# A change to a kernel

A Trainium2 kernel in Tile. Each change is traced through the code before it is run; then its result is given, and at the end why.

## The inputs

From the reference program:

~~~python
D_MODEL = 2048
BATCH = 1
SEQ = 256
DEPTH = 1
D_SSM = D_MODEL // 2
D_ATTN = D_MODEL // 2
D_MIX = D_SSM + D_ATTN
SSM_GROUP = 16
N_SSM_GROUPS = D_SSM // SSM_GROUP
SSM_STATE = 64
DT_MIN = 1e-3
DT_MAX = 1e-1
HEAD_DIM = 128
N_HEADS = D_ATTN // HEAD_DIM
N_KV = 2
HPG = N_HEADS // N_KV
CMP_LEN = 32
CMP_STRIDE = 16
CMP_HIDDEN = 256
SLC_LEN = 64
SLC_TOPK = 16
WINDOW = 512
Q_BLOCK = 128
N_BRANCH = 3
N_BUCKETS = 32
MAX_DISTANCE = 1024
PEER_HEADS = 8
PEER_NKEYS = 128
PEER_EXPERTS = PEER_NKEYS * PEER_NKEYS
PEER_DKEY = 256
PEER_TOPK = 16
PEER_CHUNK = 128
KV_COLS = N_BRANCH * 2 * N_KV * HEAD_DIM
GATE_COLS = N_BRANCH * N_HEADS
D_IN = D_SSM + D_ATTN + KV_COLS + GATE_COLS
N_ADA = 6
EPS = 1e-6
NEG = -1e30
FORCED = 1e6
_first_inputs = first_inputs
_narrow_inputs = first_inputs
CHUNK = 64
D_A = 768
K_A = 31
POOL_WINDOWS = (2, 4, 8, 16)
N_POOL_GROUPS = 4
POOL_GROUP = 128
D_B = N_POOL_GROUPS * POOL_GROUP
D_C = 768
K_C = 3
D_IN_2 = 2 * D_A + D_B + 3 * D_C
def setup_inputs(seed=0):
    out = dict(first_inputs(seed))
    for name, value in second_inputs(seed + 1).items():
        if name != "x":
            out[name + "_2"] = value
    return out
def setup_inputs(seed=0):
    import zlib
    import numpy as np
    out = dict(_drawn_inputs(seed))
    spreads = {}
    factors = {}
    for name, (base, spread) in spreads.items():
        noise = np.random.default_rng([zlib.crc32(name.encode()), seed]).standard_normal(out[name].shape)
        drawn = base * np.exp(spread * noise) if base else spread * noise
        out[name] = __import__('jax').numpy.asarray(drawn.astype(out[name].dtype))
    for name, factor in factors.items():
        out[name] = (out[name] * factor).astype(out[name].dtype)
    return out
~~~

## The kernel

This version passes the check below. Parts that the changes do not touch are left out, as marked.

~~~python
from collections import deque
from contextlib import ExitStack
import concourse.bass as bass
from concourse import mybir
F32 = mybir.dt.float32
F32R = mybir.dt.float32r
BF16 = mybir.dt.bfloat16
I32 = mybir.dt.int32
U32 = mybir.dt.uint32
AF = mybir.ActivationFunctionType
OP = mybir.AluOpType
AX = mybir.AxisListType
PSUM = bass.MemoryType.PSUM
DRAM = bass.MemoryType.DRAM
L = 256
D = 2048
KD = 16
EPS = 1e-6
NEG = -1e30
LOG2E = 1.4426950408889634
LN2_HI = 0.693359375
LN2_LO = -2.12194440e-4
MAGIC = 12582912.0
GE = 8
PE_ADA = [4, 5, 6, 7, 0, 1, 2, 3, 8, 9, 10, 11]
DVE_ADA = list(range(48, 96))
NRAW, NW, NADR, NGT = 4, 3, 2, 18
GATE_COST = 3.6
SLOW = ([1] * 9, [0] * 4, [0] * 6 + [1] * 2, [2] * 4, [1] * 16)
PEER_PUMP, MIX_PUMP = (2.6, 3.6, 3.6), (1.8, 1.8, 2.0, 1.8)
VEC = {}
_at = 0
for _name, _n in (
    ("b_ada", 96), ("norm1", 16), ("norm2", 16), ("beta", 16), ("b_glu", 8), ("final", 16),
    ("g_mix", 16), ("b_gate", 48), ("b_glu2", 12), ("w_dw_a", 186), ("b_dw_a", 6), ("ln_g", 6),
    ("ln_b", 6), ("pool_scale", 4), ("w_dw_c", 18), ("g_mlp", 16), ("g_final", 16),
    ("pe_k", 32), ("pe_v", 32), ("ssm_d", 32),
):
    VEC[_name] = (_at, _n)
    _at += _n
NVEC = _at
CON = {}
_at = 0
for _name, _n in (
    ("ident", 128), ("iota", 128), ("valid", 30), ("decay", 64), ("invcnt", 64), ("rows32", 32),
    ("spread", 128), ("shift", 512), ("flip", 128), ("onehot", 384), ("fan", 256),
):
    CON[_name] = (_at, _n)
    _at += _n
NCON, NCON2 = CON["spread"][0], CON["flip"][0]
def program(tc, I, out):
    nc = tc.nc
    V, S, G, T = nc.vector, nc.scalar, nc.gpsimd, nc.tensor
    with ExitStack() as top:
        body(top, tc, nc, V, S, G, T, I, out)
def body(top, tc, nc, V, S, G, T, I, out):
    def pool(name, space=None, stack=top):
        kw = {} if space is None else {"space": space}
        if space != DRAM:
            kw["reuse_waits"] = "tile"
        return stack.enter_context(tc.tile_pool(name=name, bufs=1, **kw))
    cp = pool("cp")
    wp = pool("wp")
    hp = pool("hp")
    start_stack = ExitStack()
    banks = [start_stack.enter_context(tc.tile_pool(name="ps0", bufs=1, space=PSUM, reuse_waits="tile"))]
    dr = pool("dr", DRAM)
    uid = [0]
    def tl(p, shape, dt=F32, tag=None, bufs=1):
        uid[0] += 1
        return p.tile(shape, dt, name=f"{tag}_{uid[0]}", tag=tag, bufs=bufs)
    def mm_bank():
        return tl(banks[0], [128, 512], F32, "mm", 3)
    def aux_bank():
        return tl(banks[0], [128, 512], F32, "aux", 3 if len(banks) > 1 else 2)
    def acc_bank():
        return tl(banks[0], [128, 512], F32, "acc", 2)
    par = tl(cp, [128, 3, 32], F32, "par")
    nc.sync.dma_start(par, I["ssm_par"])
    con = tl(cp, [128, NCON], F32, "con")
    nc.sync.dma_start(con, I["con"][:, :NCON])
    vec = tl(cp, [128, NVEC], F32, "vec")
    nc.sync.dma_start(vec, I["vec"])
    def C(name):
        a, n = CON[name]
        return con[:, a:a + n]
    def VC(name):
        a, n = VEC[name]
        return vec[:, a:a + n]
    ident = C("ident")
    ones = tl(cp, [128, 128], F32, "ones")
    V.memset(ones, 1.0)
    todo = deque()
    fill = deque()
    purse = [0.0]
    slow = deque()
    def pump(us=2.8, nslow=1):
        if fill:
            fill.popleft()()
        purse[0] = min(purse[0] + us, 6.0)
        while todo and purse[0] > 0:
            cost, fn = todo.popleft()
            with tc.issue_after(last_split[0]):
                fn()
            purse[0] -= cost
        for _ in range(nslow):
            if slow:
                slow.popleft()()
    def flush(queue):
        while queue:
            fn = queue.popleft()
            (fn[1] if queue is todo else fn)()
    last_load, last_split = [None], [None]
    def ins_of(i):
        return getattr(i, "ins", i)
    def load_behind(dst, src):
        if last_load[0] is None:
            nc.sync.dma_start(dst, src)
        else:
            with tc.issue_after(ins_of(last_load[0])):
                nc.sync.dma_start(dst, src)
    def load_half(src):
        r = tl(wp, [128, 1024], F32, "raw", NRAW)
        last_load[0] = nc.sync.dma_start(r, src)
        wh = tl(wp, [128, 1024], F32R, "wh", NW)
        wl = tl(wp, [128, 1024], F32R, "wl", NW)
        S.activation(wh, r, AF.Copy)
        last_split[0] = ins_of(V.tensor_tensor(wl, r, wh.bitcast(F32), op=OP.subtract))
        return wh, wl
    def load_w(src):
        return [load_half(src[:, i * 1024:(i + 1) * 1024]) for i in range(2)]
    adp = [None]
    def big_raw():
        return tl(adp[0][0], [128, 2048], F32, "adr", adp[0][1])
    def block(halves, b):
        wh, wl = halves[b // 8]
        o = (b % 8) * 128
        return wh[:, o:o + 128], wl[:, o:o + 128]
    def mm3(p, w, x, st, sp):
        T.matmul(p, w[0], x[0], start=st, stop=False)
        T.matmul(p, w[0], x[1], start=False, stop=False)
        T.matmul(p, w[1], x[0], start=False, stop=sp)
    class Pair:
        def __init__(self, p, n, tag, bufs):
            self.h = [tl(p, [128, 8, L], F32R, tag, bufs) for _ in range((n + 7) // 8)]
            self.l = [tl(p, [128, 8, L], F32R, tag, bufs) for _ in range((n + 7) // 8)]
        def __getitem__(self, k):
            return self.h[k // 8][:, k % 8], self.l[k // 8][:, k % 8]
    def split(dst, src, eng=None):
        S.activation(dst[0], src, AF.Copy)
        V.tensor_tensor(dst[1], src, dst[0].bitcast(F32), op=OP.subtract)
    def gemm_tile(halves, blocks, x, ks=None):
        p = mm_bank()[:, :L]
        ks = list(range(len(blocks))) if ks is None else ks
        for i, (b, k) in enumerate(zip(blocks, ks)):
            mm3(p, block(halves, b), x[k], i == 0, i == len(blocks) - 1)
        return p
    def row_sum(acc):
        p = aux_bank()[:, :L]
        T.matmul(p, ones, acc, start=True, stop=True)
        return p
    def token_sum(acc):
        p = aux_bank()[:, :2]
        for i in range(2):
            T.matmul(p[:, i:i + 1], acc[:, 128 * i:128 * i + 128], ones[:, 0:1], start=True, stop=True)
        return p
    def small():
        return tl(cp, [128, 2], F32, "nsm", 12)
    def rsqrt_tok(m):
        y, t = small(), small()
        S.activation(y, m, AF.Sqrt)
        V.reciprocal(y, y)
        V.tensor_tensor(t, y, y, op=OP.mult)
        V.tensor_tensor(t, t, m, op=OP.mult)
        V.tensor_scalar(t, t, -0.5, 1.5, op0=OP.mult, op1=OP.add)
        V.tensor_tensor(y, y, t, op=OP.mult)
        return y
    def rstd_tok(p, n):
        m = small()
        V.tensor_scalar(m, p, 1.0 / n, EPS, op0=OP.mult, op1=OP.add)
        return rsqrt_tok(m)
    def spread_tok(y, turned=False):
        dg = tl(cp, [128, 2, 128], F32, "diag", 1)
        V.tensor_tensor(dg, ident.unsqueeze(1).to_broadcast([128, 2, 128]), y.unsqueeze(2).to_broadcast([128, 2, 128]),
                        op=OP.mult)
        p = aux_bank()[:, :L]
        T.matmul(p.rearrange("p (c j) -> p j c", j=4) if turned else p, ones, dg.rearrange("p i t -> p (i t)"),
                 start=True, stop=True)
        r = tl(cp, [128, L], F32, "nrm", 3)
        S.activation(r, p, AF.Copy)
        return r
    def rstd_of(acc, n, turned=False):
        return spread_tok(rstd_tok(token_sum(acc), n), turned)
    class SumSq:
        def __init__(self, scp):
            self.acc = tl(scp, [128, L], F32, "ssq", 2)
            self.scp = scp
            self.n = 0
        def add(self, src, scale=1.0, eng=V):
            if self.n == 0:
                S.activation(self.acc, src, AF.Square, scale=scale)
            else:
                t = tl(self.scp, [128, L], F32, "sqt", 2)
                S.activation(t, src, AF.Square, scale=scale)
                eng.tensor_tensor(self.acc, self.acc, t, op=OP.add)
            self.n += 1
    def scaled_pair(dst, src, gain, rstd, shift, scp):
        t = tl(scp, [128, L], F32, "hft", 2)
        V.scalar_tensor_tensor(t, src, gain, rstd, op0=OP.mult, op1=OP.mult)
        S.activation(dst[0], t, AF.Identity, bias=shift)
        V.scalar_tensor_tensor(dst[1], t, shift, dst[0].bitcast(F32), op0=OP.add, op1=OP.subtract)
    def gained(dst, src, gain):
        S.activation(dst[0], src, AF.Copy, scale=gain)
        V.scalar_tensor_tensor(dst[1], src, gain, dst[0].bitcast(F32), op0=OP.mult, op1=OP.subtract)
    b1 = ExitStack()
# ... lines 216 to 219 left out
    def xtile():
        return tl(cp, [128, 8, L], F32, "b8", 3)
    craw = tl(cp, [128, 16], F32, "craw")
    nc.sync.dma_start(craw, I["c_fm"])
    csig = tl(cp, [128, 16], F32, "csig")
    S.activation(csig, craw, AF.Sigmoid)
# ... lines 226 to 230 left out
    def early_raw():
        n = turn[0] = turn[0] + 1
        if n % 4 == 3:
            return [xtile().rearrange("p a b -> p (a b)")]
        if n % 4 == 0:
            return [tl(kp, [128, 1024], F32, "t4", 2) for _ in range(2)]
        return [big_raw()]
    def ada_parts(b, early=False):
# ... lines 239 to 257 left out
        return [lambda c=c: part(c) for c in range(4)]
    def ada_block(b, early=True):
        for fn in ada_parts(b, early):
            fn()
    def cb_make():
        cb = xtile().rearrange("p a b -> p (a b)")
        nc.sync.dma_start(cb, I["c"].to_broadcast([128, D]))
        sg = big_raw()
        S.activation(sg, cb, AF.Sigmoid)
        V.tensor_tensor(cb, cb, sg, op=OP.mult)
        return cb
    def ada_tile(j):
        raw = big_raw()
        load_behind(raw, I["w_ada_dve"][DVE_ADA.index(j)])
        V.scalar_tensor_tensor(raw, raw, 1.0, cb, op0=OP.mult, op1=OP.mult, accum_out=ada[:, j:j + 1])
    xs = [xtile() for _ in range(2)]
# ... lines 274 to 303 left out
        for i, (wh, wl) in enumerate(halves):
# ... lines 305 to 322 left out
    def smx(n, dt=F32):
        return tl(sp_, [128, n], dt, f"sm{n}", {32: 24, 64: 8, 96: 16}[n])
    def sm():
        return smx(32)
    lr, li, ld = par[:, 0], par[:, 1], par[:, 2]
    def tt(o, a, b, op):
        V.tensor_tensor(o, a, b, op=op)
        return o
    def expo(x, n_=32):
        def sm(dt=F32):
            return smx(n_, dt)
        t = sm()
        V.tensor_scalar(t, x, -87.0, 88.0, op0=OP.max, op1=OP.min)
        n = sm()
        V.tensor_scalar(n, t, LOG2E, MAGIC, op0=OP.mult, op1=OP.add)
# ... lines 338 to 345 left out
        V.tensor_scalar(n, n, 127.0, 8388608.0, op0=OP.add, op1=OP.mult)
        ni = sm(I32)
        V.tensor_copy(ni, n)
        V.scalar_tensor_tensor(q, q, 1.0, ni.bitcast(F32), op0=OP.add, op1=OP.mult)
        return q
    def sincos(x, n_):
        def sm(dt=F32):
            return smx(n_, dt)
        n = sm()
        V.tensor_scalar(n, x, 0.6366197723675814, MAGIC, op0=OP.mult, op1=OP.add)
# ... lines 356 to 363 left out
        V.tensor_single_scalar(q1, q, 1, op=OP.bitwise_and)
        q2 = sm(I32)
        V.tensor_scalar(q2, q, 1, 1, op0=OP.arith_shift_right, op1=OP.bitwise_and)
        qx = sm(I32)
        V.tensor_tensor(qx, q1, q2, op=OP.bitwise_xor)
# ... lines 369 to 374 left out
        V.scalar_tensor_tensor(s, s, 1.0, r, op0=OP.add, op1=OP.mult)
# ... lines 376 to 380 left out
        V.tensor_scalar(c, c, 1.0, None, op0=OP.add)
# ... lines 382 to 395 left out
    def cmul(ore, oim, are, aim, bre, bim, t1, t2, minus=None, eng=V):
        eng.tensor_tensor(t1, are, bre, op=OP.mult)
        eng.tensor_tensor(t2, aim, bim, op=OP.mult)
        eng.tensor_tensor(ore, t1, t2, op=OP.subtract)
        eng.tensor_tensor(t1, are if minus is None else minus, bim, op=OP.mult)
        eng.tensor_tensor(t2, aim, bre, op=OP.mult)
        eng.tensor_tensor(oim, t1, t2, op=OP.add if minus is None else OP.subtract)
    def ssm_params():
# ... lines 404 to 445 left out
        for lev in range(2):
            P_ = ph[:, lev]
# ... lines 448 to 487 left out
        pw = aux_bank().rearrange("p (r x) -> p r x", r=2)
# ... lines 489 to 491 left out
        def a_(r):
            return apow[:, r, :, q0:q0 + 4].rearrange("p k i -> p i k").unsqueeze(3).to_broadcast([128, 4, 5, 16])
        def c_(r):
            return cst[:, r].unsqueeze(2).to_broadcast([128, 4, 5, 16])
# ... lines 496 to 498 left out
        def w_(r):
            return wt[:, 3, r, q0:q0 + 4].unsqueeze(2).to_broadcast([128, 4, 16])
# ... lines 501 to 508 left out
    FULL = list(range(16))
# ... lines 510 to 513 left out
    def t1k():
        return tl(sp_, [128, L], F32, "t1", 9)
    def by_row(d, q):
        return d[q].rearrange("j h i c -> (h i) j c")
    def ssm_store_u(t, p):
        u = t1k().rearrange("p (j c) -> p j c", j=4)
        S.activation(u, p.rearrange("p (c j) -> p j c", j=4), AF.Copy)
        for q in range(2):
            nc.scalar.dma_start(by_row(udr[t], q), u[64 * q:64 * q + 64])
        nc.gpsimd.dma_start(bias[:, t], udr[t].rearrange("q j h i c -> (q j h) (i c)"))
# ... lines 524 to 552 left out
        def ph_(lev, r):
            p = ph[:, lev, r, q0:q0 + 4]
            return (p.unsqueeze(2) if lev == 0 else p.unsqueeze(3)).to_broadcast([128, 4, 8, 8])
        def v8(x):
            return x.rearrange("p (i a b) -> p i a b", i=4, a=8)
# ... lines 558 to 573 left out
        st = sts[t % len(sts)]
        def c63(x):
            return x.rearrange("p (i c) -> p i c", i=4)[:, :, 0:63]
# ... lines 577 to 587 left out
        up, kop, cop, st = mid.pop(t)
        py = aux_bank()[:, :L].rearrange("p (i c) -> p i c", i=4)
# ... lines 590 to 650 left out
    def compress(s):
        got = {}
        def part(c):
# ... lines 654 to 687 left out
            else:
                q = aux_bank()[:, :256].rearrange("p (g d) -> p g d", g=2)
                for g in range(2):
                    for m in range(2):
                        T.matmul(q[:, g], hid[:, m, 128 * g:128 * g + 128], w2[:, 1, m], start=(m == 0), stop=(m == 1))
                S.activation(vc, q, AF.Copy)
        return [lambda c=c: part(c) for c in range(4)]
    fill.extend(compress(0) + compress(1))
    gate = tl(ap_, [128, 2, 32], F32, "gate")
    p = aux_bank()[:, :64].rearrange("p (i g) -> p i g", i=2)
    for i in range(2):
        T.transpose(p[:, i], gsig[:, i * 128:(i + 1) * 128], ident[:32, :32])
    V.tensor_copy(gate, p)
    def relative():
        rb = tl(ap_, [33, 8], F32, "rb")
        V.memset(rb, NEG)
        nc.sync.dma_start(rb[0:32], I["rel_bias"])
        p = aux_bank()[:8, :384]
        T.matmul(p, rb, con2[:33, 128:512], start=True, stop=True)
        rv = tl(ap_, [8, 384], F32, "rv")
        V.tensor_copy(rv, p)
        rdr = tl(dr, [8, 384], F32, "rdr")
        nc.sync.dma_start(rdr, rv)
        for hh in range(8):
            hk = tl(ap_, [128, L], F32, "t1", 8)
            nc.sync.dma_start(hk, bass.AP(tensor=rdr.tensor, offset=rdr.offset + hh * 384, ap=[[1, 128], [1, L]]))
            p = aux_bank()[:, :L]
            T.matmul(p, con2[:, 0:128], hk, start=True, stop=True)
            S.activation(bias[:, hh], p, AF.Copy)
    vsw = tl(ap_, [128, 2, 512], F32, "vsw")
    for f in range(4):
        vt = tl(ap_, [128, L], F32, "t1", 8)
        S.activation(vt, gemm_tile(load_w(win[17 + f]), FULL, h1), AF.Copy)
        p = aux_bank()[:, :L].rearrange("p (i d) -> p i d", i=2)
        for i in range(2):
            T.transpose(p[:, i], vt[:, 128 * i:128 * i + 128], ident)
# ... lines 724 to 730 left out
    def q_tile(f):
        qy[f] = tl(ap_, [128, L], F32, "qy", 11)
        S.activation(qy[f], gemm_tile(load_w(win[9 + f]), FULL, h1), AF.Copy, scale=128.0 ** -0.5)
        pump(0, SLOW[2][f])
    def compressed(g):
        p2 = aux_bank()[:, :256].rearrange("p (i t) -> p i t", i=2)
        for i in range(2):
            nk = 7 if i == 0 else 15
            p = aux_bank()[:, :64].rearrange("p (h n) -> p h n", h=4)
            for hd in range(4):
                T.matmul(p[:, hd, :15], qy[4 * g + hd][:, i * 128:(i + 1) * 128], kc[:, g, 0:15], start=True, stop=True)
            lc = tl(ap_, [128, 4, 16], F32, "lc", 2)
            lv = lc[:, :, :nk]
            V.tensor_tensor(lv, p[:, :, :nk], bias[:, 4 * g:4 * g + 4, 31 + 128 * (1 - i):256:16], op=OP.add)
            mx = tl(ap_, [128, 4], F32, "mx8", 4)
            V.tensor_reduce(mx, lv, axis=AX.X, op=OP.max)
            V.tensor_tensor(lv, lv, mx.unsqueeze(2).to_broadcast([128, 4, nk]), op=OP.subtract)
            S.activation(lv, lv, AF.Exp)
            sm4 = tl(ap_, [128, 4], F32, "mx8", 4)
# ... lines 750 to 753 left out
            G.memset(pc, 0.0)
            V.tensor_tensor(lv, lv, C("valid")[:, 15 * i:15 * i + nk].unsqueeze(1).to_broadcast([128, 4, nk]), op=OP.mult)
            V.tensor_tensor(pc[:, :, :nk], lv, sm4.unsqueeze(2).to_broadcast([128, 4, nk]), op=OP.mult)
            T.transpose(p2[:, i], pc.rearrange("p h n -> p (h n)"), ident)
        S.activation(ptc[:, g].rearrange("p (i t) -> p i t", i=2), p2, AF.Copy)
# ... lines 759 to 761 left out
    def attend_a(hd):
        soft[hd] = []
        for i in range(2):
            n = 128 * (i + 1)
            p = aux_bank()[:, :2 * n].rearrange("p (b s) -> p b s", b=2)
            T.matmul(p, qy[hd][:, i * 128:(i + 1) * 128], ksw[:, hd // 4, :, :n], start=True, stop=True)
            lg = tl(ap_, [128, 2, n], F32, f"lg{i}", 3)
            bsl = bias[:, hd, 128 * (1 - i):256]
            V.tensor_tensor(lg, p, bsl.unsqueeze(1).to_broadcast([128, 2, n]), op=OP.add)
            mx = tl(ap_, [128, 2], F32, "mx2", 8)
            V.tensor_reduce(mx, lg, axis=AX.X, op=OP.max, negate=True)
            sm2 = tl(ap_, [128, 2], F32, "mx2", 8)
            for b in range(2):
# ... lines 775 to 777 left out
            for b in range(2):
                S.activation(lg[:, b], lg[:, b], AF.Copy, scale=sm2[:, b:b + 1])
            soft[hd].append(lg)
    def attend_b(hd):
        g = hd // 4
        pts = []
        for i, lg in enumerate(soft.pop(hd)):
            pt = aux_bank()[:, :256 * (i + 1)].rearrange("p (b s t) -> p b s t", b=2, t=128)
            for b in range(2):
                for s in range(i + 1):
                    T.transpose(pt[:, b, s], lg[:, b, s * 128:(s + 1) * 128], ident)
            pts_ = tl(ap_, [128, 2, i + 1, 128], F32, f"pts{i}", 2)
            S.activation(pts_, pt, AF.Copy)
            pts.append(pts_)
        po = acc_bank()[:, :L]
        r = 32 * (hd % 4)
        T.matmul(po, vc[r:r + 32, g], ptc[r:r + 32, g], start=True, stop=False)
        for i in range(2):
            for b in range(2):
                for s in range(i + 1):
                    T.matmul(po[:, i * 128:(i + 1) * 128], vsw[:, s, b * 256 + g * 128:b * 256 + g * 128 + 128],
                             pts[i][:, b, s], start=False, stop=(i == 1 and b == 1 and s == 1))
        ss_a.add(po)
        mixed[8 + hd] = tl(ap_, [128, L], F32R, "qy", 11), ql[hd // 4][:, hd % 4]
        gained(mixed[8 + hd], po, VC("beta")[:, 8 + hd:9 + hd])
    q_tile(0)
    q_tile(1)
# ... lines 805 to 814 left out
    compressed(1)
    zp = Pair(hp, 8, "hp", 4)
    for t in range(8):
        split(zp[t], z8[:, t])
    ss_s = SumSq(norm)
    zm = Pair(hp, 8, "hp", 4)
    for c in range(4):
        hv = load_w(I["w_glu"][c])
        for f in range(2):
# ... lines 824 to 830 left out
            mixed[t] = zm[t]
            gained([v.rearrange("p (c j) -> p j c", j=4) for v in zm[t]], o.rearrange("p (j c) -> p j c", j=4),
                   VC("beta")[:, t:t + 1])
        if c == 0:
# ... lines 835 to 843 left out
    V.tensor_tensor(g1, ada[:, 32:48], VC("b_ada")[:, 32:48], op=OP.add)
    xs = [xtile() for _ in range(2)]
    for i in range(2):
        nc.sync.dma_start(xs[i], I["x"][:, i * 8:(i + 1) * 8, :])
    ss2 = SumSq(norm)
    def out_tile(d):
        hv = load_w(I["w_out"][d])
        p = mm_bank().rearrange("p (s t) -> p s t", s=2)
        for s in (1, 0):
            for k in range(8 * s, 8 * s + 8):
                mm3(p[:, s], block(hv, k), mixed[k], k == 8 * s, k == 8 * s + 7)
        return p
    ahead = deque([out_tile(0)])
    rs = [None, rstd_of(ss_a.acc, 1024)]
    for d in range(16):
        if d < 15:
            ahead.append(out_tile(d + 1))
        if d == 0:
            rs[0] = rstd_of(ss_s.acc, 1024, True)
        p = ahead.popleft()
        xt = xs[d // 8][:, d % 8]
        t1, t2 = tl(ap_, [128, L], F32, "t1", 8), tl(ap_, [128, L], F32, "t1", 8)
        V.tensor_tensor(t1, p[:, 1], rs[1], op=OP.mult)
        V.tensor_tensor(t2, p[:, 0], rs[0], op=OP.mult)
        G.tensor_tensor(t1, t1, t2, op=OP.add)
        V.scalar_tensor_tensor(xt, t1, g1[:, d:d + 1], xt, op0=OP.mult, op1=OP.add)
        ss2.add(xt, eng=G if d < 15 else V)
        pump(0, SLOW[4][d])
    flush(slow)
    gain2 = tl(cp, [128, 16], F32, "gain2")
    V.tensor_tensor(gain2, ada[:, 64:80], VC("b_ada")[:, 64:80], op=OP.add)
    V.scalar_tensor_tensor(gain2, gain2, 1.0, VC("norm2"), op0=OP.add, op1=OP.mult)
    sh2 = tl(cp, [128, 16], F32, "sh2")
    V.tensor_tensor(sh2, ada[:, 48:64], VC("b_ada")[:, 48:64], op=OP.add)
    rstd2 = rstd_of(ss2.acc, D)
    b1.close()
    pp = ExitStack()
    pe = pool("pe", stack=pp)
    xdr = tl(dr, [128, 16, L], F32, "xdr")
    for i in range(2):
        nc.sync.dma_start(xdr[:, 8 * i:8 * i + 8], xs[i])
    h2 = Pair(hp, 16, "hp", 4)
    for k in range(KD):
        scaled_pair(h2[k], xs[k // 8][:, k % 8], gain2[:, k:k + 1], rstd2, sh2[:, k:k + 1], norm)
    acts = {}
    eslot = tl(pe, [128, 3, L], F32, "eslot")
    se_stack = ExitStack()
    se_ = pool("sel", stack=se_stack)
    keys = tl(se_, [128, 2, 128], F32, "keys")
    nc.sync.dma_start(keys, I["peer_keys"])
    iota = C("iota")
    iota16 = tl(se_, [128, 16], BF16, "iota16")
    V.tensor_copy(iota16, iota[:, 0:16])
    v12 = [tl(se_, [128, 8, 2, 16], F32, "v12", 2) for _ in range(2)]
    i12 = [tl(se_, [128, 8, 2, 16], U32, "i12", 2) for _ in range(2)]
    sv = [tl(se_, [128, 8, 16], F32, "sv", 2) for _ in range(2)]
    si = [tl(se_, [128, 8, 16], U32, "si", 2) for _ in range(2)]
    def top16(vals, idx, src, n):
        V.max(vals[:, 0:8], src)
        V.max_index(idx[:, 0:8], vals[:, 0:8], src)
        rest = tl(se_, [128, 128], F32, "rest", 2)[:, :n]
        V.match_replace(rest, vals[:, 0:8], src, -3.0e38)
        V.max(vals[:, 8:16], rest)
        V.max_index(idx[:, 8:16], vals[:, 8:16], rest)
    def select(hd, q1, q2):
        for i in range(2):
            p = aux_bank()[:, :256]
            T.matmul(p[:, 0:128], q1[:, i * 128:(i + 1) * 128], keys[:, 0], start=True, stop=True)
            T.matmul(p[:, 128:256], q2[:, i * 128:(i + 1) * 128], keys[:, 1], start=True, stop=True)
            sc = tl(se_, [128, 2, 128], F32, "sc", 2)
            S.activation(sc.rearrange("p a b -> p (a b)"), p, AF.Copy)
            for a in range(2):
                yield
                top16(v12[i][:, hd, a], i12[i][:, hd, a], sc[:, a], 128)
            yield
            cand = tl(se_, [128, 88], F32, "cand", 2)
            for r0, nr, w, at in ((0, 1, 16, 0), (1, 3, 8, 16), (4, 12, 4, 40)):
                V.tensor_tensor(cand[:, at:at + nr * w].rearrange("p (r c) -> p r c", r=nr),
                                v12[i][:, hd, 0, r0:r0 + nr].unsqueeze(2).to_broadcast([128, nr, w]),
                                v12[i][:, hd, 1, 0:w].unsqueeze(1).to_broadcast([128, nr, w]), op=OP.add)
            top16(sv[i][:, hd], si[i][:, hd], cand, 88)
            yield
    esel = [tl(se_, [128, 3, 128], F32, "esel", 2) for _ in range(2)]
    def slots(i, h0, nh):
        n = 16 * nh
        heads = slice(h0, h0 + nh)
        es = esel[i][:, :, 16 * h0:16 * h0 + n]
        pos = si[i][:, heads].rearrange("p h s -> p (h s)")
        sh = tl(se_, [128, 3, n], U32, "sh", 1)
        V.tensor_single_scalar(sh[:, 0], pos, 3, op=OP.logical_shift_right)
        V.tensor_single_scalar(sh[:, 1], pos, 2, op=OP.logical_shift_right)
# ... lines 935 to 939 left out
        V.scalar_tensor_tensor(r, f[:, 0], -1.0, r, op0=OP.add, op1=OP.max)
        V.tensor_scalar(u, r, 4.0, 24.0, op0=OP.mult, op1=OP.add)
        V.tensor_scalar(w, r, 8.0, 8.0, op0=OP.mult, op1=OP.add)
        V.tensor_tensor(u, u, w, op=OP.min)
        V.scalar_tensor_tensor(u, r, 16.0, u, op0=OP.mult, op1=OP.min)
        yield
        rc = tl(se_, [128, 2, n], BF16, "rc", 1)
        V.tensor_copy(rc[:, 0], r)
        V.tensor_tensor(rc[:, 1], f[:, 2], u, op=OP.subtract)
        num = tl(se_, [128, nh, 2, 16], BF16, "num", 1)
        V.tensor_copy(num, i12[i][:, heads])
        for a in range(2):
            yield
            hot = tl(se_, [128, n, 16], BF16, "hot", 1)
            V.tensor_tensor(hot, rc[:, a].unsqueeze(2).to_broadcast([128, n, 16]),
                            iota16.unsqueeze(1).to_broadcast([128, n, 16]), op=OP.is_equal)
            h4 = hot.rearrange("p (h s) r -> p h s r", h=nh)
            V.tensor_tensor(h4, h4, num[:, :, a].unsqueeze(2).to_broadcast([128, nh, 16, 16]), op=OP.mult)
            yield
            for m in (8, 4, 2):
                V.tensor_tensor(hot[:, :, 0:m], hot[:, :, 0:m], hot[:, :, m:2 * m], op=OP.add)
            V.tensor_tensor(es[:, a], hot[:, :, 0], hot[:, :, 1], op=OP.add)
        yield
        e = sv[i][:, heads]
        top = tl(se_, [128, nh], F32, "first", 1)
        V.tensor_copy(top, e[:, :, 0])
        V.tensor_tensor(e, e, top.unsqueeze(2).to_broadcast([128, nh, 16]), op=OP.subtract)
        S.activation(e, e, AF.Exp)
        se = tl(se_, [128, nh], F32, "se", 1)
        V.tensor_reduce(se, e, axis=AX.X, op=OP.add)
        V.reciprocal(se, se)
        V.tensor_tensor(es[:, 2].rearrange("p (h s) -> p h s", h=nh), e, se.unsqueeze(2).to_broadcast([128, nh, 16]), op=OP.mult)
        yield
        if h0 + nh < 8:
            return
        p = aux_bank()[:, :384].rearrange("p (a t) -> p a t", a=3)
        for a in range(3):
            T.transpose(p[:, a], esel[i][:, a], ident)
        S.activation(eslot[:, :, i * 128:(i + 1) * 128], p, AF.Copy)
    def in_pieces(run, n, cost):
        for _ in range(n):
            todo.append((cost, lambda: next(run, None)))
    NG = 128 // GE
    gdr = tl(dr, [16, 128, 128, 16], F32, "gdr")
    gst = {}
    AHEAD = 6
    def up_tile(g, e):
        if e == 0:
            acts[g] = tl(pe, [128, GE, L], F32, "act", AHEAD)
        p = gemm_tile(load_w(I["peer_u"][g * GE + e]), FULL, h2)
        S.activation(acts[g][:, e], p, AF.Gelu_apprx_tanh)
    def gate_tokens(b):
        if b % 2 == 0:
            gst[0] = tl(ga, [128, 128, 16], F32, "gst", 2)
        st = gst[0]
        io = iota.unsqueeze(1).to_broadcast([128, 4, 128])
        for q in range(2):
            t = 8 * b + 4 * q
            def fan(col):
                return col[:, t:t + 4].unsqueeze(2).to_broadcast([128, 4, 128])
            oh2 = tl(ga, [128, 4, 128], F32R, "oh2", 2)
            oh1 = tl(ga, [128, 4, 128], F32, "oh1", 2)
            row = tl(ga, [128, 4, 2, 128], F32R, "row", 2)
            V.tensor_tensor(oh1, io, fan(eslot[:, 0]), op=OP.is_equal)
            V.tensor_tensor(oh2, io, fan(eslot[:, 1]), op=OP.is_equal)
            for j in range(4):
                S.activation(row[:, j, 0], oh1[:, j], AF.Copy, scale=gh[:, t + j:t + j + 1].bitcast(F32))
            G.tensor_tensor(row[:, :, 1], oh1, fan(gl), op=OP.mult)
            for i in range(2):
                p = aux_bank().rearrange("p (t a e) -> p t a e", t=2, a=2)
                for j in range(2):
                    T.matmul(p[:, j].rearrange("p a e -> p (a e)"), oh2[:, 2 * i + j],
                             row[:, 2 * i + j].rearrange("p a e -> p (a e)"), start=True, stop=True)
                at = (t + 2 * i) % 16
                o = st[:, :, at:at + 2].rearrange("p e t -> p t e")
                S.activation(o, p[:, :, 0], AF.Copy)
                V.tensor_tensor(o, p[:, :, 1], o, op=OP.add)
        if b % 2:
            nc.sync.dma_start(gdr[b // 2], st)
    def weigh(g):
        gt = tl(pw, [128, 16, GE, 16], F32, "p8", 4)
        nc.sync.dma_start(gt, gdr[:, :, g * GE:(g + 1) * GE, :].rearrange("b p e t -> p b e t"))
        a = acts.pop(g)
        w = Pair(pw, GE, "p8", 4)
        for q in range(4):
            sl = slice(q * GE // 4, (q + 1) * GE // 4)
            V.tensor_tensor(a[:, sl].rearrange("p e (b t) -> p e b t", t=16), a[:, sl].rearrange("p e (b t) -> p e b t", t=16),
                            gt[:, :, sl].rearrange("p b e t -> p e b t"), op=OP.mult)
            S.activation(w.h[0][:, sl], a[:, sl], AF.Copy)
            V.tensor_tensor(w.l[0][:, sl], a[:, sl], w.h[0][:, sl].bitcast(F32), op=OP.subtract)
        return w
    def down(src, w, d_done):
        for dp in range(8):
            hv = load_w(src[dp])
            for f in range(2):
                p = gemm_tile(hv, list(range(8 * f, 8 * f + 8)), w)
                d_done(2 * dp + f, p)
    ups = deque((g, e) for g in range(NG) for e in range(GE))
    for hd in range(8):
        qs = []
        for a in range(2):
            q = tl(se_, [128, L], F32, "pq", 4)
            S.activation(q, gemm_tile(load_w(I["peer_w_q"][2 * hd + a]), FULL, h2), AF.Copy)
            qs.append(q)
            pump(PEER_PUMP[0])
        in_pieces(select(hd, *qs), 8, 0.9)
        if hd >= 2:
            up_tile(*ups.popleft())
            pump(PEER_PUMP[0])
        if hd % 4 == 3:
            for i in range(2):
                in_pieces(slots(i, hd - 3, 4), 8, 0.9)
    while todo:
        up_tile(*ups.popleft())
        pump(PEER_PUMP[1])
    se_stack.close()
    ga_stack = ExitStack()
    ga = pool("gates", stack=ga_stack)
    gh, gl = tl(ga, [128, L], F32R, "gh"), tl(ga, [128, L], F32, "gl")
    S.activation(gh, eslot[:, 2], AF.Copy)
    V.tensor_tensor(gl, eslot[:, 2], gh.bitcast(F32), op=OP.subtract)
    for b in range(32):
        todo.append((GATE_COST, lambda b=b: gate_tokens(b)))
    while todo:
        up_tile(*ups.popleft())
        pump(PEER_PUMP[2])
    ga_stack.close()
    pw = pool("pw", stack=pp)
    while len(ups) > (NG - AHEAD) * GE:
        up_tile(*ups.popleft())
    ss3, ss4 = SumSq(norm), SumSq(norm)
    gmix = tl(cp, [128, 16], F32, "gmix")
    V.tensor_tensor(gmix, VC("final"), VC("g_mix"), op=OP.mult)
    last = {}
    def moe_done(d, p):
        xt = xs[d // 8][:, d % 8]
        if g == 0:
            S.activation(xt, p, AF.Copy)
            return
        if g < NG - 1:
            V.tensor_tensor(xt, p, xt, op=OP.add)
            if g == NG - 2:
                V.scalar_tensor_tensor(xt, xt, g2[:, d:d + 1], last["x"][d // 8][:, d % 8], op0=OP.mult, op1=OP.add)
            return
        V.scalar_tensor_tensor(xt, p, g2[:, d:d + 1], xt, op0=OP.mult, op1=OP.add)
        eng = G if d < 14 else V
        ss3.add(xt, eng=eng)
        ss4.add(xt, scale=VC("final")[:, d:d + 1], eng=eng)
        gained(last["h"][d], xt, gmix[:, d:d + 1])
    adp[0] = pw, 1
    g2 = tl(cp, [128, 16], F32, "g2")
    for g in range(NG):
        w = weigh(g)
        if 1 <= g <= 8:
            for j in range(2):
                ada_tile(78 + 2 * g + j)
        if g == NG - 2:
            V.tensor_tensor(g2, ada[:, 80:96], VC("b_ada")[:, 80:96], op=OP.add)
            last["x"] = [tl(pe, [128, 8, L], F32, "act", AHEAD) for _ in range(2)]
            for i in range(2):
                nc.sync.dma_start(last["x"][i], xdr[:, 8 * i:8 * i + 8])
        if g == NG - 1:
            h = last["h"] = Pair(hp, 16, "hp", 4)
        down(I["peer_v"][g], w, moe_done)
        for e in range(GE):
            if ups:
                up_tile(*ups.popleft())
    p3 = token_sum(ss3.acc)
    m4 = small()
    V.tensor_scalar(m4, p3, EPS / D, EPS * EPS, op0=OP.mult, op1=OP.add)
    V.scalar_tensor_tensor(m4, token_sum(ss4.acc), 1.0 / D, m4, op0=OP.mult, op1=OP.add)
    rab = spread_tok(rsqrt_tok(m4))
    ra = spread_tok(rstd_tok(p3, D))
    pp.close()
    p2_ = ExitStack()
    b2 = pool("b2", stack=p2_)
    abc = Pair(b2, 16, "B8", 4)
    early_stack = ExitStack()
    b2e = pool("b2e", stack=early_stack)
    def u1():
        return tl(b2e, [128, L], F32, "u1", 8)
    def later(cost, fn, *a, **kw):
        todo.append((cost, lambda: fn(*a, **kw)))
    r2 = tl(b2e, [128, L], F32, "r2")
    V.tensor_tensor(r2, rab, rab, op=OP.mult)
    def rescale(k):
        xt = xs[k // 8][:, k % 8]
        V.scalar_tensor_tensor(xt, xt, VC("final")[:, k:k + 1], ra, op0=OP.mult, op1=OP.mult)
    w_in2 = I["w_in2"]
    ua = tl(b2e, [128, 6, 30 + L], F32, "ua")
    V.memset(ua[:, :, 0:30], 0.0)
    va = tl(b2e, [128, 6, L], F32, "va")
    mu = tl(b2e, [128, L], F32, "mu")
    wa = VC("w_dw_a").rearrange("p (i k) -> p i k", i=6)
    def conv_a(i):
        def first():
            V.tensor_scalar(va[:, i], ua[:, i, 0:L], wa[:, i, 0:1], VC("b_dw_a")[:, i:i + 1], op0=OP.mult, op1=OP.add)
        def tap(k):
            V.scalar_tensor_tensor(va[:, i], ua[:, i, k:k + L], wa[:, i, k:k + 1], va[:, i], op0=OP.mult, op1=OP.add)
        def total():
            if i == 0:
                V.tensor_copy(mu, va[:, 0])
            else:
                V.tensor_tensor(mu, mu, va[:, i], op=OP.add)
        later(0.4, first)
        for k in range(1, 31):
            later(0.35, tap, k)
        later(0.35, total)
    for i in range(6):
        pa = gemm_tile(load_w(w_in2[2 * i]), FULL, h)
        ta = u1()
        V.tensor_tensor(ta, pa, rab, op=OP.mult)
        pump(MIX_PUMP[0])
        pg = gemm_tile(load_w(w_in2[2 * i + 1]), FULL, h)
        sg = u1()
        V.tensor_tensor(sg, pg, rab, op=OP.mult)
        S.activation(sg, sg, AF.Sigmoid, bias=VC("b_glu2")[:, 6 + i:7 + i])
        V.scalar_tensor_tensor(ua[:, i, 30:], ta, VC("b_glu2")[:, i:i + 1], sg, op0=OP.add, op1=OP.mult)
        pump(MIX_PUMP[0])
        conv_a(i)
    for k in range(KD):
# ... lines 1161 to 1163 left out
    for i in range(6):
        gc = u1()
        S.activation(gc, gemm_tile(load_w(w_in2[12 + 2 * i]), FULL, h), AF.Copy)
        pump(MIX_PUMP[1])
        px = gemm_tile(load_w(w_in2[13 + 2 * i]), FULL, h)
        cin = tl(b2e, [128, 2 + L], F32, "cin", 2)
        V.memset(cin[:, 0:2], 0.0)
        V.tensor_tensor(gc, px, gc, op=OP.mult)
# ... lines 1172 to 1176 left out
        V.tensor_tensor(co, co, rab, op=OP.mult)
        convs.append(co)
        pump(MIX_PUMP[1] - 0.8)
    for i in range(6):
        t = u1()
        V.tensor_tensor(t, gemm_tile(load_w(w_in2[24 + i]), FULL, h), convs[i], op=OP.mult)
        split(abc[10 + i], t)
        pump(MIX_PUMP[0])
    wg = tl(b2e, [128, 4, 128], F32, "wg")
    nc.sync.dma_start(wg, I["w_pool"])
    def pooled(g, zb):
        w = 2 << g
# ... lines 1189 to 1198 left out
        V.tensor_tensor(po[:, 0:16], po[:, 0:16], zb[:, 0:16], op=OP.subtract)
        p = aux_bank()[:, :L]
        T.matmul(p, wg[:, g], po, start=True, stop=True)
        t = u1()
        S.activation(t, p, AF.Copy, scale=VC("pool_scale")[:, g:g + 1])
        split(abc[6 + g], t)
    for g in range(4):
        zb = u1()
        V.tensor_tensor(zb, gemm_tile(load_w(w_in2[30 + g]), FULL, h), rab, op=OP.mult)
        pump(MIX_PUMP[3])
        todo.appendleft((2.5, lambda g=g, zb=zb: pooled(g, zb)))
    ln = {}
    def ln_mean():
        ln["mean"] = tl(b2e, [128, L], F32, "mu2")
        S.activation(ln["mean"], row_sum(mu), AF.Copy, scale=1.0 / 768)
        ln["ss"] = SumSq(norm)
    def ln_center(i):
        V.tensor_tensor(va[:, i], va[:, i], ln["mean"], op=OP.subtract)
        ln["ss"].add(va[:, i])
    def ln_rstd():
        ln["r"] = rstd_of(ln["ss"].acc, 768)
    def ln_silu(i):
        t = u1()
        V.scalar_tensor_tensor(t, va[:, i], VC("ln_g")[:, i:i + 1], ln["r"], op0=OP.mult, op1=OP.mult)
        sg = u1()
        S.activation(sg, t, AF.Sigmoid, bias=VC("ln_b")[:, i:i + 1])
        V.scalar_tensor_tensor(t, t, VC("ln_b")[:, i:i + 1], sg, op0=OP.add, op1=OP.mult)
        split(abc[i], t)
# ... lines 1227 to 1234 left out
    def gate_row(d):
        gates[d] = []
        for b in range(3):
            gt = tl(b2, [128, L], F32, "gt", NGT)
            V.tensor_tensor(gt, gemm_tile(load_w(I["w_gate"][3 * d + b]), FULL, h), rab, op=OP.mult)
            S.activation(gt, gt, AF.Sigmoid, bias=VC("b_gate")[:, 16 * b + d:16 * b + d + 1])
            gates[d].append(gt)
            if todo:
                pump(MIX_PUMP[2])
    def merge(d):
        if not branch:
            early_stack.close()
            branch["merged"] = Pair(pool("b2l", stack=p2_), 16, "mg", 4)
        hv = load_w(I["w_abc"][d])
        gts = gates.pop(d)
        for b, (lo, hi) in enumerate(((0, 6), (6, 10), (10, 16))):
            bl = list(range(lo, hi))
            p = gemm_tile(hv, bl, abc, ks=bl)
            V.tensor_tensor(gts[b], p, gts[b], op=OP.mult)
        V.tensor_tensor(gts[0], gts[0], gts[1], op=OP.add)
        V.tensor_tensor(gts[0], gts[0], gts[2], op=OP.add)
        split(branch["merged"][d], gts[0])
    at = 0
    for d in range(16):
        gate_row(d)
        if len(gates) * 3 + 3 > NGT:
            flush(todo)
        for _ in range(2):
            if not todo and at <= d:
                merge(at)
                at += 1
    while at < 16:
        merge(at)
        at += 1
    merged = branch["merged"]
    ss5 = SumSq(norm)
    hm = Pair(hp, 16, "hp", 4)
    for d in range(16):
        p = gemm_tile(load_w(I["w_o"][d]), FULL, merged)
        xt = xs[d // 8][:, d % 8]
        V.tensor_tensor(xt, p, xt, op=OP.add)
        ss5.add(xt)
        gained(hm[d], xt, VC("g_mlp")[:, d:d + 1])
    r5 = rstd_of(ss5.acc, D)
    p2_.close()
# ... lines 1280 to 1283 left out
    def mlp_up(g):
        hid[g] = Pair(ml, 8, "hid", 6)
        for e in range(8):
            p = gemm_tile(load_w(I["w_up"][8 * g + e]), FULL, hm)
            t = tl(ml, [128, L], F32, "m1", 4)
            V.tensor_tensor(t, p, r5, op=OP.mult)
            V.scalar_tensor_tensor(t, t, 0.0, t, op0=OP.max, op1=OP.mult)
            split(hid[g][e], t)
    mlp_up(0)
    for g in range(8):
        if g + 1 < 8:
            mlp_up(g + 1)
        def mlp_done(d, p, last=(g == 7)):
            xt = xs[d // 8][:, d % 8]
            V.tensor_tensor(xt, p, xt, op=OP.add)
            if last:
                ss6.add(xt)
                S.activation(xt, xt, AF.Copy, scale=VC("g_final")[:, d:d + 1])
        down(I["w_down"][g], hid.pop(g), mlp_done)
    r6 = rstd_of(ss6.acc, D)
    for d in range(16):
        xt = xs[d // 8][:, d % 8]
        (G if d % 8 in (1, 6) else V).tensor_tensor(xt, xt, r6, op=OP.mult)
        if d % 2:
            nc.sync.dma_start(out[d - 1:d + 1].rearrange("d p t -> p d t"), xs[d // 8][:, d % 8 - 1:d % 8 + 1])
    p3_.close()
def _fm(w, blocks=None):
    import numpy as np
    k, f = w.shape
    return np.ascontiguousarray(w.reshape(k // 128, 128, f // 128, 128).transpose(2, 1, 0, 3)).reshape(f // 128, 128, k)
def _cols(v):
    return v.reshape(-1, 128).T
def _spread(w, axis):
    import numpy as np
    w = np.moveaxis(w, axis, 0)
    v = w.reshape((-1, 4, 2, 16) + w.shape[1:])
    v = np.moveaxis(v, 1, 3).reshape(w.shape)
    return np.moveaxis(v, 0, axis)
def layout(a):
# ... lines 1323 to 1345 left out
    r["w_out"] = _fm(np.concatenate([_spread(w[:1024], 0), w[1024:]]))
    def st(v):
        return v.reshape(32, 2, 64).transpose(1, 2, 0).reshape(128, 32)
    ldt = np.broadcast_to(a["ssm_log_dt"][0][:, None], (64, 64))
# ... lines 1350 to 1421 left out
def kernel(**inputs):
# ... lines 1423 to 1428 left out
    I = {k[3:]: nc.dram_tensor(k, v.shape, mybir.dt.from_np(v.dtype), kind="ExternalInput").ap() for k, v in arrays.items()}
    out = nc.dram_tensor("out_0", (16, 128, L), F32, kind="ExternalOutput").ap()
# ... lines 1431 to 1436 left out
~~~

## The check

Each version is built for the chip and then run in the instruction-level simulator with its race detector on. The run must end, and the outputs must be finite and agree with the reference within bounds. A version can fail by a data race, a semaphore race, a deadlock, NaN or inf, wrong values, a read of memory that it has not written, or a refusal by the build. The simulator fills memory that was never written with NaN and refuses most reads of bytes that still belong to an earlier tile. Tile gives a tile its slot at its first write; tiles of one tag take their slots in the order in which the code first writes them, while other ready work may be reordered; a deadlock over slots is found when the kernel is built. The race detector takes semaphore waits and drains, with what follows from them, as order. Queue order serves between TensorE's matmuls and transposes, except in the row-tile case below; on another engine it does not order a compute instruction's write after an earlier compute instruction's read, whatever the distance. It also counts as data races, when nothing orders them, two engines on one PSUM bank and 32-partition quadrant, reads included; two matmuls from different row tiles of one tiling mode into one bank and quadrant; and two Pool instructions in which different Q7 cores both read or both write the same 16 partitions, the cores being counted from each operand's start partition. A wait on an engine's compute instruction covers its earlier compute instructions. Most reads of SBUF or PSUM bytes last written under another tensor's name are refused, padding included.

## Change 1, to the kernel above

~~~diff
--- before.py
+++ after.py
@@ -22,12 +22,13 @@
 LN2_LO = -2.12194440e-4
 MAGIC = 12582912.0
 GE = 8
+AHEAD = 7
 PE_ADA = [4, 5, 6, 7, 0, 1, 2, 3, 8, 9, 10, 11]
 DVE_ADA = list(range(48, 96))
 NRAW, NW, NADR, NGT = 4, 3, 2, 18
-GATE_COST = 3.6
+GATE_COST, LEAD = 1.8, 2
 SLOW = ([1] * 9, [0] * 4, [0] * 6 + [1] * 2, [2] * 4, [1] * 16)
-PEER_PUMP, MIX_PUMP = (2.6, 3.6, 3.6), (1.8, 1.8, 2.0, 1.8)
+PEER_PUMP, MIX_PUMP = (2.6, 2.6, 3.5), (1.8, 1.8, 2.0, 1.8)
 VEC = {}
 _at = 0
 for _name, _n in (
@@ -886,6 +887,8 @@
     for k in range(KD):
         scaled_pair(h2[k], xs[k // 8][:, k % 8], gain2[:, k:k + 1], rstd2, sh2[:, k:k + 1], norm)
     acts = {}
+    free = [tl(pe, [128, GE, L], F32, f"act{i}") for i in range(AHEAD - 2)]
+    free[2:2] = xs
     eslot = tl(pe, [128, 3, L], F32, "eslot")
     se_stack = ExitStack()
     se_ = pool("sel", stack=se_stack)
@@ -982,51 +985,60 @@
     NG = 128 // GE
     gdr = tl(dr, [16, 128, 128, 16], F32, "gdr")
     gst = {}
-    AHEAD = 6
     def up_tile(g, e):
         if e == 0:
-            acts[g] = tl(pe, [128, GE, L], F32, "act", AHEAD)
+            acts[g] = free.pop(0)
         p = gemm_tile(load_w(I["peer_u"][g * GE + e]), FULL, h2)
         S.activation(acts[g][:, e], p, AF.Gelu_apprx_tanh)
-    def gate_tokens(b):
-        if b % 2 == 0:
+    rows = deque()
+    def gate_rows(q):
+        t = 4 * q
+        io = iota.unsqueeze(1).to_broadcast([128, 4, 128])
+        def fan(col):
+            return col[:, t:t + 4].unsqueeze(2).to_broadcast([128, 4, 128])
+        oh2 = tl(ga, [128, 4, 128], F32R, "oh2", LEAD + 1)
+        oh1 = tl(ga, [128, 4, 128], F32, "oh1", 2)
+        row = tl(ga, [128, 4, 2, 128], F32R, "row", LEAD + 1)
+        V.tensor_tensor(oh1, io, fan(eslot[:, 0]), op=OP.is_equal)
+        V.tensor_tensor(oh2, io, fan(eslot[:, 1]), op=OP.is_equal)
+        for j in range(4):
+            S.activation(row[:, j, 0], oh1[:, j], AF.Copy, scale=gh[:, t + j:t + j + 1].bitcast(F32))
+        G.tensor_tensor(row[:, :, 1], oh1, fan(gl), op=OP.mult)
+        rows.append((oh2, row))
+    def gate_tokens(q):
+        if q % 4 == 0:
             gst[0] = tl(ga, [128, 128, 16], F32, "gst", 2)
-        st = gst[0]
-        io = iota.unsqueeze(1).to_broadcast([128, 4, 128])
-        for q in range(2):
-            t = 8 * b + 4 * q
-            def fan(col):
-                return col[:, t:t + 4].unsqueeze(2).to_broadcast([128, 4, 128])
-            oh2 = tl(ga, [128, 4, 128], F32R, "oh2", 2)
-            oh1 = tl(ga, [128, 4, 128], F32, "oh1", 2)
-            row = tl(ga, [128, 4, 2, 128], F32R, "row", 2)
-            V.tensor_tensor(oh1, io, fan(eslot[:, 0]), op=OP.is_equal)
-            V.tensor_tensor(oh2, io, fan(eslot[:, 1]), op=OP.is_equal)
-            for j in range(4):
-                S.activation(row[:, j, 0], oh1[:, j], AF.Copy, scale=gh[:, t + j:t + j + 1].bitcast(F32))
-            G.tensor_tensor(row[:, :, 1], oh1, fan(gl), op=OP.mult)
-            for i in range(2):
-                p = aux_bank().rearrange("p (t a e) -> p t a e", t=2, a=2)
-                for j in range(2):
-                    T.matmul(p[:, j].rearrange("p a e -> p (a e)"), oh2[:, 2 * i + j],
-                             row[:, 2 * i + j].rearrange("p a e -> p (a e)"), start=True, stop=True)
-                at = (t + 2 * i) % 16
-                o = st[:, :, at:at + 2].rearrange("p e t -> p t e")
-                S.activation(o, p[:, :, 0], AF.Copy)
-                V.tensor_tensor(o, p[:, :, 1], o, op=OP.add)
-        if b % 2:
-            nc.sync.dma_start(gdr[b // 2], st)
-    def weigh(g):
-        gt = tl(pw, [128, 16, GE, 16], F32, "p8", 4)
+        oh2, row = rows.popleft()
+        for i in range(2):
+            p = (acc_bank if i else aux_bank)().rearrange("p (t a e) -> p t a e", t=2, a=2)
+            for j in range(2):
+                T.matmul(p[:, j].rearrange("p a e -> p (a e)"), oh2[:, 2 * i + j],
+                         row[:, 2 * i + j].rearrange("p a e -> p (a e)"), start=True, stop=True)
+            at = 4 * (q % 4) + 2 * i
+            o = gst[0][:, :, at:at + 2].rearrange("p e t -> p t e")
+            S.activation(o, p[:, :, 0], AF.Copy)
+            V.tensor_tensor(o, p[:, :, 1], o, op=OP.add)
+        if q % 4 == 3:
+            nc.sync.dma_start(gdr[q // 4], gst[0])
+    def gate_step(q):
+        if q >= LEAD:
+            gate_tokens(q - LEAD)
+        if q < 64:
+            gate_rows(q)
+    def gates_of(g):
+        gt = tl(pw, [128, 16, GE, 16], F32, "p8", 5)
         nc.sync.dma_start(gt, gdr[:, :, g * GE:(g + 1) * GE, :].rearrange("b p e t -> p b e t"))
+        return gt
+    def weigh(g, gt):
         a = acts.pop(g)
-        w = Pair(pw, GE, "p8", 4)
+        w = Pair(pw, GE, "p8", 5)
         for q in range(4):
             sl = slice(q * GE // 4, (q + 1) * GE // 4)
             V.tensor_tensor(a[:, sl].rearrange("p e (b t) -> p e b t", t=16), a[:, sl].rearrange("p e (b t) -> p e b t", t=16),
                             gt[:, :, sl].rearrange("p b e t -> p e b t"), op=OP.mult)
             S.activation(w.h[0][:, sl], a[:, sl], AF.Copy)
             V.tensor_tensor(w.l[0][:, sl], a[:, sl], w.h[0][:, sl].bitcast(F32), op=OP.subtract)
+        free.append(a)
         return w
     def down(src, w, d_done):
         for dp in range(8):
@@ -1058,51 +1070,56 @@
     gh, gl = tl(ga, [128, L], F32R, "gh"), tl(ga, [128, L], F32, "gl")
     S.activation(gh, eslot[:, 2], AF.Copy)
     V.tensor_tensor(gl, eslot[:, 2], gh.bitcast(F32), op=OP.subtract)
-    for b in range(32):
-        todo.append((GATE_COST, lambda b=b: gate_tokens(b)))
+    for q in range(64 + LEAD):
+        todo.append((GATE_COST, lambda q=q: gate_step(q)))
     while todo:
         up_tile(*ups.popleft())
         pump(PEER_PUMP[2])
     ga_stack.close()
     pw = pool("pw", stack=pp)
-    while len(ups) > (NG - AHEAD) * GE:
-        up_tile(*ups.popleft())
     ss3, ss4 = SumSq(norm), SumSq(norm)
     gmix = tl(cp, [128, 16], F32, "gmix")
     V.tensor_tensor(gmix, VC("final"), VC("g_mix"), op=OP.mult)
-    last = {}
     def moe_done(d, p):
-        xt = xs[d // 8][:, d % 8]
+        xt, sm = xs[d // 8][:, d % 8], total[d // 8][:, d % 8]
         if g == 0:
-            S.activation(xt, p, AF.Copy)
+            S.activation(sm, p, AF.Copy)
             return
         if g < NG - 1:
-            V.tensor_tensor(xt, p, xt, op=OP.add)
+            V.tensor_tensor(sm, p, sm, op=OP.add)
             if g == NG - 2:
-                V.scalar_tensor_tensor(xt, xt, g2[:, d:d + 1], last["x"][d // 8][:, d % 8], op0=OP.mult, op1=OP.add)
+                V.scalar_tensor_tensor(xt, sm, g2[:, d:d + 1], xt, op0=OP.mult, op1=OP.add)
             return
         V.scalar_tensor_tensor(xt, p, g2[:, d:d + 1], xt, op0=OP.mult, op1=OP.add)
         eng = G if d < 14 else V
         ss3.add(xt, eng=eng)
         ss4.add(xt, scale=VC("final")[:, d:d + 1], eng=eng)
-        gained(last["h"][d], xt, gmix[:, d:d + 1])
+        gained(last[d], xt, gmix[:, d:d + 1])
     adp[0] = pw, 1
     g2 = tl(cp, [128, 16], F32, "g2")
+    gt = gates_of(0)
+    for _ in range(2):
+        up_tile(*ups.popleft())
+    w = weigh(0, gt)
+    wn = weigh(1, gates_of(1))
+    while len(ups) > (NG - AHEAD) * GE:
+        up_tile(*ups.popleft())
+    total = [free.pop(0) for _ in range(2)]
     for g in range(NG):
-        w = weigh(g)
+        if g:
+            w = wn if g == 1 else weigh(g, gates_of(g))
         if 1 <= g <= 8:
             for j in range(2):
                 ada_tile(78 + 2 * g + j)
         if g == NG - 2:
             V.tensor_tensor(g2, ada[:, 80:96], VC("b_ada")[:, 80:96], op=OP.add)
-            last["x"] = [tl(pe, [128, 8, L], F32, "act", AHEAD) for _ in range(2)]
             for i in range(2):
-                nc.sync.dma_start(last["x"][i], xdr[:, 8 * i:8 * i + 8])
+                nc.sync.dma_start(xs[i], xdr[:, 8 * i:8 * i + 8])
         if g == NG - 1:
-            h = last["h"] = Pair(hp, 16, "hp", 4)
+            h = last = Pair(hp, 16, "hp", 4)
         down(I["peer_v"][g], w, moe_done)
         for e in range(GE):
-            if ups:
+            if g > 1 and ups:
                 up_tile(*ups.popleft())
     p3 = token_sum(ss3.acc)
     m4 = small()
~~~

### Trace

**Step 1. The diff, hunk by hunk.**
- Constants: `AHEAD = 7` is now global, `GATE_COST, LEAD = 1.8, 2`, and `PEER_PUMP` becomes (2.6, 2.6, 3.5).
- `free`: five tiles `act0`..`act4` in `pe`, one slot each, with `xs` spliced in at index 2.
- `up_tile` takes `free.pop(0)` instead of a new "act" tile.
- Gates: `gate_rows(q)`, `gate_tokens(q)` and `gate_step(q)` replace the old `gate_tokens(b)`. Tags "oh2" and "row" get 3 slots, and the second PSUM bank comes from tag "acc".
- `gates_of` and `weigh(g, gt)`: tag "p8" goes from 4 to 5 slots, and `weigh` appends its buffer to `free`.
- Gate loop: 66 steps instead of 32.
- `moe_done`: the sum moves from `xs` to `total`; `last` becomes the Pair itself.
- Main loop: weigh(0) and weigh(1) are hoisted, `total` is popped from `free`, `xs` is reloaded from `xdr` at g=14, and ups run only for g > 1.

**Step 2. Can `free.pop(0)` meet an empty list?** `free` = [act0, act1, xs0, xs1, act2, act3, act4], 7 entries, so 56 up tiles may run before a `weigh` gives one back. The hoisted code adds 2 tiles before weigh(0), so at most 54 may run in the paced loops.
- Heads: each head queues 8 pieces at 0.9, and 16 more follow heads 3 and 7. `purse` is capped at 6.0. Head 1's first pump starts at the cap for any starting purse from -1.8 up: 7 pieces, -0.3; then 2.3, 1 piece, 1.4.
- Head 2: 4.0 gives 5 pieces, -0.5; 2.1 gives 3, -0.6; after the new 8, 2.0 gives 3, -0.7, leaving 5.
- Head 3: 1.9 gives 3; 1.8 gives 2, at 0.0; 8 more; 2.6 gives 3, -0.1, leaving 5. With 16 added, 21.
- Heads 4 to 7: 12 pumps, ceil(31.1/0.9) = 35 pieces. Left: 21+32+16-35 = 34, purse -0.4. Ups so far: 6.
- `while todo` at 2.6: k pumps must exceed (29.7+0.4)/2.6 = 11.58, so 12 ups. Total 18, purse 0.2.
- Gates: 66 steps at 1.8; 3.5k + 0.2 > 117 gives k = 34. Total 52.

52 + 2 = 54, within 56, with a margin of two. The starting purse depends partly on left-out parts, but a moderate debt moves this by a tile at most.

**Step 3. The list afterwards.** At tile 49 (g=6, e=0) `free` hands out act4 and is empty. weigh(0) appends act0 and weigh(1) appends act1. The loop `len(ups) > 72` runs tiles 55 and 56, both in group 6, without a pop. `total` = [act0, act1]. At g=2, `weigh` frees xs0 and group 7 takes it. Then g=3 gives xs1 to 8, g=4 act2 to 9, g=5 act3 to 10, g=6 act4 to 11, g=7 xs0 to 12, g=8 xs1 to 13, g=9 act2 to 14, g=10 act3 to 15. Each group is filled before its `weigh`. Nothing holds act0 or act1 besides `total`. The pop order closes this.

**Step 4. Is `xs` still needed when it is overwritten?** Group 2 starts at tile 17. The last earlier readers are `nc.sync.dma_start(xdr[...], xs[i])` and `scaled_pair`, both traced before; the write to the same tile object is a tracked WAR. The shape is [128, 8, 256] F32 and GE is 8, so they match. The last use as an activation buffer is weigh(12) for xs0 and weigh(13) for xs1. At g=14 the DMA `xs[i]` from `xdr` comes after both in program order, before `down`. The bytes keep the name of `xs` throughout. The third "b8" slot can stay with `cb`; no new `xtile` is added.

**Step 5. Arithmetic in `moe_done`.** g=0 writes all 16 rows of `total` (d//8, d%8) from PSUM. g=1..14 add. At g=14 `xt = sm*g2 + x`; at g=15 `xt = p*g2 + xt`. This is the old sum. `g2` is written at g=14 before its reads; ada columns 80..95 come from g=1..8 as before. `last[d]` resolves to the Pair made at g=15, and its "hp" slots come from `h2`, whose last reader is group 15's ups at g=10. The name `total` inside `conv_a` is a local function, so it does not rebind the list.

**Step 6. Does the gate pipeline pair its rows rightly?** Step 0: rows(0). Step 1: rows(1). Step 2: tokens(0), then rows(2). Step 3: tokens(1), then rows(3), which needs the slot of rows(0), already read by tokens(0). Three slots suffice. Step 63: tokens(61), rows(63). Steps 64 and 65: tokens(62), tokens(63). `rows` is FIFO.

Position: old `(t + 2i) % 16` with t = 4q equals `4*(q%4) + 2*i`. `gst[0]` is new at q%4 == 0, filled with 16 tokens through q%4 == 3, then stored to `gdr[q // 4]`, indices 0..15. Eight writes of two tokens cover 16 columns, so no byte is left unwritten.

**Step 7. PSUM.** Each half uses a full bank, 2·2·128 = 512 fp32. Tags: mm 3, aux at most 3, acc 2, total 8 banks, the eight that exist. "acc" already serves `attend_b`. Where `banks` changes is left out; whether a pool holds still another tag cannot be read, but `acc_bank` is an existing helper sized to make exactly eight.

Inside a bank, could ScalarE and VectorE read together? `S.activation(o, ...)` writes `o`, and the V add reads `o`, so they are ordered. Two `start=True` matmuls in one bank: the Trainium skill's PSUM page says the flag clears bits, not data, and neither product is added to later. Both use 128 partitions, so no row tiles differ.

**Step 8. "p8" slots.** First writes: gt0→1, wh0→2, wl0→3, gt1→4, wh1→5, wl1→slot 1, which gt0 leaves after weigh(0)'s four multiplies. No PE work sits in that wait. At g=2: gt2 takes slot 4 (gt1 done), wh2 and wl2 take slots 2 and 3 after down(0), which is earlier in the code. At g=3: gt3 and the pair need w1's slots 5 and 1 and gt2's 4, all released by down(1) and weigh(2). At no point does a release depend on a later instruction, so no cycle forms.

**Step 9. The `issue_after` edges.** `pump` puts VectorE work behind `last_split`, which needs only raw, wh and wl slots held by earlier gemms. gate_tokens' matmuls follow rows two steps old. No earlier gemm waits on the gate tiles: "mm" banks are separate from "aux" and "acc".

**Step 10. DRAM and space.** gates_of(0) reads all 16 blocks of `gdr`; the last store comes from step 65, traced before, and the tile history orders it. Per partition: `pe` goes from 48+3 to 40+3 KiB; gates from 34 to 40 (oh2 +2, row +4), a joint -2; `pw` from 40 to 48, a joint 0. The sel phase falls by 8. Nothing grows.

**Step 11. Operands.** GpSimd still handles only SBUF (`oh1`, `gl`, `row`). VectorE in `moe_done` takes one PSUM input. ScalarE writes `total` in SBUF. All are legal.

**Step 12. Weighing.** No fault was found. The riskiest new access is the reuse of `xs` as activation storage; it is closed by the earlier store to `xdr` and the reload at g=14, after weigh(13). The next risk is the count of 54 against 56 before the first append. The remaining doubt is the unseen bank switch. The forecast is that the version passes.

Verdict before the run: it passes the check (chance of passing: 86 in 100).

### Result

The version passed the check.

## Why change 1 passed

A near version deadlocked:

~~~text
DeadlockException: Deadlock detected!
Tile act_2005_11494 (needed by I-11556, InstActivation from kernel.py::990) is waiting for a slot of tag 'act' of pool 'pe' (bufs=5); all of that tag's slots are held by act_1256_6844, act_1472_8309, act_1582_9019, act_1723_9844, act_1864_10669.
Tile mm_2064_11815 (needed by I-11816, InstMatmult from kernel.py::140) is waiting for a slot of tag 'mm' of pool 'ps' (bufs=3); all of that tag's slots are held by mm_2012_11507, mm_2029_11609, mm_2047_11713.
[cut]
~~~

From that version to this one (the hunks that bear on the fault; 4 others are left out):

~~~diff
--- before.py
+++ after.py
@@ -23,4 +23,5 @@
 MAGIC = 12582912.0
 GE = 8
+AHEAD = 7
 PE_ADA = [4, 5, 6, 7, 0, 1, 2, 3, 8, 9, 10, 11]
 DVE_ADA = list(range(48, 96))
@@ -28,5 +29,5 @@
 GATE_COST, LEAD = 1.8, 2
 SLOW = ([1] * 9, [0] * 4, [0] * 6 + [1] * 2, [2] * 4, [1] * 16)
-PEER_PUMP, MIX_PUMP = (2.6, 3.6, 3.6), (1.8, 1.8, 2.0, 1.8)
+PEER_PUMP, MIX_PUMP = (2.6, 2.6, 3.5), (1.8, 1.8, 2.0, 1.8)
 VEC = {}
 _at = 0
@@ -887,4 +888,6 @@
         scaled_pair(h2[k], xs[k // 8][:, k % 8], gain2[:, k:k + 1], rstd2, sh2[:, k:k + 1], norm)
     acts = {}
+    free = [tl(pe, [128, GE, L], F32, f"act{i}") for i in range(AHEAD - 2)]
+    free[2:2] = xs
     eslot = tl(pe, [128, 3, L], F32, "eslot")
     se_stack = ExitStack()
@@ -983,8 +986,7 @@
     gdr = tl(dr, [16, 128, 128, 16], F32, "gdr")
     gst = {}
-    AHEAD = 5
     def up_tile(g, e):
         if e == 0:
-            acts[g] = tl(pe, [128, GE, L], F32, "act", AHEAD)
+            acts[g] = free.pop(0)
         p = gemm_tile(load_w(I["peer_u"][g * GE + e]), FULL, h2)
         S.activation(acts[g][:, e], p, AF.Gelu_apprx_tanh)
@@ -1035,4 +1039,5 @@
             S.activation(w.h[0][:, sl], a[:, sl], AF.Copy)
             V.tensor_tensor(w.l[0][:, sl], a[:, sl], w.h[0][:, sl].bitcast(F32), op=OP.subtract)
+        free.append(a)
         return w
     def down(src, w, d_done):
@@ -1093,9 +1095,18 @@
         ss3.add(xt, eng=eng)
         ss4.add(xt, scale=VC("final")[:, d:d + 1], eng=eng)
-        gained(last["h"][d], xt, gmix[:, d:d + 1])
+        gained(last[d], xt, gmix[:, d:d + 1])
     adp[0] = pw, 1
     g2 = tl(cp, [128, 16], F32, "g2")
+    gt = gates_of(0)
+    for _ in range(2):
+        up_tile(*ups.popleft())
+    w = weigh(0, gt)
+    wn = weigh(1, gates_of(1))
+    while len(ups) > (NG - AHEAD) * GE:
+        up_tile(*ups.popleft())
+    total = [free.pop(0) for _ in range(2)]
     for g in range(NG):
-        w = weigh(g)
+        if g:
+            w = wn if g == 1 else weigh(g, gates_of(g))
         if 1 <= g <= 8:
             for j in range(2):
~~~

The riskiest place is the number of up tiles issued before any activation buffer comes back. Only `weigh` returns one, and the first `weigh` follows both paced loops.

The near version used tag "act" with `AHEAD = 5`, room for 40 tiles. Counted from the printed costs with `PEER_PUMP` (2.6, 3.6, 3.6), its loops run 6 + 9 + 33 = 48. Tile 41 starts a sixth group. The message shows this: `act_2005_11494` waits while five act tiles hold all 5 slots, and the stalled Gelu writes leave the mm banks held, so a later matmul waits too. The `weigh` that would free a slot comes after those gemms.

Here `free` holds five act tiles plus the two of `xs`, so 56 tiles fit. The loops run 6 + 12 + 34 = 52, two more precede `weigh(0, gt)`, and `free.append(a)` follows. The starting kernel had 6 buffers, 48 tiles, and its loops ran 6 + 9 + 31 = 46.

Borrowing `xs` is safe because `xdr` saved it earlier, `total` takes over the sum, and `xs` is reloaded at `g == NG - 2`, after group 13, its last borrower, was weighed.

The deciding rule comes from the message and the check's text: a tile needs a free slot at its first write, and a release that depends on work stuck behind that write cannot serve it.

The trace in hindsight. The forecast was right. Step 2 decided it: 52 paced tiles plus 2, against 56. Recounted, its purse values, piece counts and totals hold, and the same method gives 48 against 40 for the near version, which deadlocked. Step 3's rotation of buffers, step 8's five slots and step 10's sizes also hold. Step 2's starting purse and its allowance of "a tile at most" rested on left-out parts; step 7's bank switch did too. The pass settles for the build that the list did not run empty and that the banks fit. Behaviour on a chip was not run.

To carry over. When a change alters pump budgets, job costs or the number of activation buffers, count the tiles issued before the first release and compare that with buffers times tiles per group. When a live tile is lent out as a buffer, also check that it was saved before and is reloaded after its last borrower.
